# A change to a kernel

A Trainium2 kernel in raw Bass. Each change is traced through the code before it is run; then its result is given, and at the end why.

## The inputs

From the reference program:

~~~python
D_MODEL = 2048
BATCH = 1
SEQ = 256
DEPTH = 2
N_MIXERS = 2
POOL_WINDOWS = (2, 4, 8, 16)
N_POOL_GROUPS = 4
POOL_GROUP_DIM = D_MODEL // N_POOL_GROUPS
ATTN_PATTERNS = ((128, 1), (512, 4), (2048, 16))
N_ATTN_GROUPS = 3
HEAD_DIM = 128
N_SLOTS = 8
GROUP_WIDTH = N_SLOTS * HEAD_DIM
QKV_WIDTH = 3 * N_ATTN_GROUPS * GROUP_WIDTH
BLOCK = 128
N_TOTAL_HEADS = N_ATTN_GROUPS * N_SLOTS
D_FF = 4 * D_MODEL
LN_EPS = 1e-5
DEEPNORM_ALPHA = (2 * DEPTH) ** 0.25
DEEPNORM_BETA = (8 * DEPTH) ** -0.25
N_POOL_LAYERS = (DEPTH + 1) // 2
N_ATTN_LAYERS = DEPTH // 2
DEPTH_2 = 1
MIX_WIDTH = D_MODEL
SSM_WIDTH = MIX_WIDTH // 2
SSM_GROUP = 16
SSM_GROUPS = SSM_WIDTH // SSM_GROUP
SSM_STATE = 64
DT_MIN = 1e-3
DT_MAX = 1e-1
QK_NOPE_DIM = 128
QK_ROPE_DIM = 64
V_HEAD_DIM = 128
MLA_WIDTH = MIX_WIDTH - SSM_WIDTH
MLA_HEADS = MLA_WIDTH // V_HEAD_DIM
Q_LORA_RANK = D_MODEL // 4
KV_LORA_RANK = D_MODEL // 8
ROPE_THETA = 10000.0
Q_BLOCK = 128
CONV_WIDTH = 3
RMS_EPS = 1e-6
def setup_inputs(seed=0):
    out = dict(first_inputs(seed))
    for name, value in second_inputs(seed + 1).items():
        if name != "x":
            out[name + "_2"] = value
    return out
def setup_inputs(seed=0):
    import zlib
    import numpy as np
    out = dict(_drawn_inputs(seed))
    spreads = {}
    factors = {'attn_norm_w_2': 3.322,
     'ssm_lambda_re_2': 200.0,
     'ssm_lambda_im_2': 32.088,
     'ssm_log_dt_2': 35.856,
     'ssm_b_re_2': 44.576,
     'ssm_b_im_2': 45.088,
     'ssm_c_re_2': 44.448,
     'ssm_c_im_2': 44.68,
     'ssm_b_glu_2': 3.357}
    for name, (base, spread) in spreads.items():
        noise = np.random.default_rng([zlib.crc32(name.encode()), seed]).standard_normal(out[name].shape)
        drawn = base * np.exp(spread * noise) if base else spread * noise
        out[name] = __import__('jax').numpy.asarray(drawn.astype(out[name].dtype))
    for name, factor in factors.items():
        out[name] = (out[name] * factor).astype(out[name].dtype)
    return out
~~~

## The kernel

This version passes the check below. Parts that the changes do not touch are left out, as marked.

~~~python
from contextlib import ExitStack
import concourse.bass as bass
from concourse import mybir
F32 = mybir.dt.float32
F32R = mybir.dt.float32r
I32 = mybir.dt.int32
ALU = mybir.AluOpType
ACT = mybir.ActivationFunctionType
AX = mybir.AxisListType
P = 128
T = 256
D = 2048
DT = D // P
# ... lines 14 to 16 left out
SLOTS = 4
CW = 2048
# ... lines 19 to 28 left out
PAD = 16
STEP = 4
ROUND = 8
# ... lines 32 to 38 stand in the diff
QUAD, N_QUADS = {}, 0
for _name, _n in STAGES:
    QUAD[_name] = N_QUADS
# ... lines 42 to 62 left out
FEAT, N_FEAT = {}, 0
# ... lines 64 to 68 left out
CONST, N_CONST = {}, 0
# ... lines 70 to 107 left out
        self.eng, self.sem, self.n, self.it, self.per = eng, sem, 0, None, 0
# ... lines 109 to 111 left out
    def settle(self):
        if self.it is None:
            self.eng.wait_ge(self.sem, self.n)
        else:
            self.eng.wait_ge(self.sem, self.it * self.per + self.n)
    def enter(self, it, per):
        self.it, self.per, self.start = it, per, self.n
    def leave(self, times):
        assert self.n - self.start == self.per, (self.n - self.start, self.per)
        self.it = None
        self.n = self.start + self.per * times
def build(nc, x_t, x_rows, gain_rows, weights, ssm_compact, ssm_skip, features, consts, dist_table, ssm_lam, positions, out):
    with ExitStack() as ctx:
        def sem(name):
            return ctx.enter_context(nc.semaphore(name))
        def sb(name, shape, dt=F32, scope=ctx):
            return scope.enter_context(nc.sbuf_tensor(name, shape, dt))
        feat = sb("feat", [P, N_FEAT])
        const = sb("const", [P, N_CONST])
# ... lines 131 to 140 left out
        lam = sb("lam", [P, 3, 32])
        par = sb("par", [P, 7, 32])
# ... lines 143 to 145 left out
        c_pow = sb("c_pow", [P, 3, STEP + 1, 32])
        z_pow = sb("z_pow", [P, 3, STEP, 32])
        rope_wave = sb("rope_wave", [P, T])
        sb("spare", [P, T])
        pos_i = rope_wave[:].bitcast(I32)
# ... lines 151 to 154 left out
        raw = sb("raw", [P, SLOTS, CW])
        whi = sb("whi", [P, SLOTS, CW], F32R)
        wlo = sb("wlo", [P, SLOTS, CW], F32R)
# ... lines 158 to 163 left out
        x_in = at("x_in", 32, [P, DT, T])
# ... lines 165 to 240 left out
        def wait_used(eng, q, s=SLOTS - 1):
            eng.wait_ge(chunk_used, q * SLOTS + (SLOTS + s + 1))
# ... lines 243 to 246 left out
        def fcol(name, i):
            return feat[:, bass.ds(FEAT[name] + i, 1)]
        def ccol(name, a=0, n=None, rows=P):
            n = dict(CONSTS)[name] - a if n is None else n
            return const[0:rows, CONST[name] + a:CONST[name] + a + n]
# ... lines 252 to 260 stand in the diff
            sem(n) for n in ("tail_done", "tok_var", "tok_std", "tok_xc", "tok_turned", "tok_y", "x_scaled", "row_used"))
        rows_landed = {n: sem("rows_landed_" + n) for n in ("mix0", "mlp0", "mix1", "mlp1", "final")}
        rows_biased, rows_squared, first_rstd = sem("rows_biased"), sem("rows_squared"), sem("first_rstd")
        block_free = sem("block_free")
        down_free = sem("down_free")
        tile_summed = sem("tile_summed")
        rows_made, rows_staged, rows_turned = sem("rows_made"), sem("rows_staged"), sem("rows_turned")
        hidden_ready, hidden_hi, hidden_lo = sem("hidden_ready"), sem("hidden_hi"), sem("hidden_lo")
        conv_start, conv_done, sig_ready = sem("conv_start"), sem("conv_done"), sem("sig_ready")
        pad_ready, summed, pooled, pooled_hi, pooled_lo = (sem(n) for n in ("pad_ready", "summed", "pooled", "pooled_hi", "pooled_lo"))
        y_hi, y_lo, powers_ready = sem("y_hi"), sem("y_lo"), sem("powers_ready")
        norm_sq, norm_var, norm_std, norm_y, norm_hi, norm_lo = (
            sem(n) for n in ("norm_sq", "norm_var", "norm_std", "norm_y", "norm_hi", "norm_lo"))
        qk_summed, v_ready = sem("qk_summed"), sem("v_ready")
        scores_done, shift_ready, exp_done, prob_ready = sem("scores_done"), sem("shift_ready"), sem("exp_done"), sem("prob_ready")
        turned, turned_copied, head_done, head_hi, head_lo = (sem(n) for n in ("turned", "turned_copied", "head_done", "head_hi", "head_lo"))
        compact_landed, skip_landed, job_ready, job_turned, job_lags, job_copied, lags_copied, inner_ready, tables_stored, inner_stored = (
            sem(n) for n in ("compact_landed", "skip_landed", "job_ready", "job_turned", "job_lags", "job_copied", "lags_copied",
                             "inner_ready", "tables_stored", "inner_stored"))
        drive_landed = [sem(f"drive_landed{i}") for i in range(3)]
        read_landed, fill_free = sem("read_landed"), sem("fill_free")
        angles_ready, trig_ready, table_ready = sem("angles_ready"), sem("trig_ready"), sem("table_ready")
        drive_done, state_copied, scan_done, scan_rest_done, y_done, y_ready = (
            sem(n) for n in ("drive_done", "state_copied", "scan_done", "scan_rest_done", "y_done", "y_ready"))
        ssm_sq, ssm_var, ssm_root, ssm_high, ssm_low, y_other = (sem(n) for n in ("ssm_sq", "ssm_var", "ssm_root", "ssm_high", "ssm_low", "y_other"))
        gelu_sq, gelu_arg, gelu_sig, gelu_ready, gelu_hi_ready, gelu_lo_ready, glu_sig, gated = (
            sem(n) for n in ("gelu_sq", "gelu_arg", "gelu_sig", "gelu_ready", "gelu_hi_ready", "gelu_lo_ready", "glu_sig", "gated"))
        m_q, m_q_copied, m_kv_copied, k_wave_ready, rope_done, rope_ready, m_score, m_shift, m_exp, m_prob, m_turned, m_pt, m_out, m_out_copied = (
            sem(n) for n in ("m_q", "m_q_copied", "m_kv_copied", "k_wave_ready", "rope_done", "rope_ready", "m_score", "m_shift", "m_exp", "m_prob",
                             "m_turned", "m_pt", "m_out", "m_out_copied"))
        act_steps, dve_steps, pool_steps = sem("act_steps"), sem("dve_steps"), sem("pool_steps")
# ... lines 292 to 358 left out
        def copy_y(op, hf, n, rest):
            a, k = n // 4, n % 4
            banks, tiles = (slice(4, 6), slice(0, 4)) if hf == 0 else (slice(6, 7), slice(4, 6)) if rest else (slice(7, 8), slice(6, 8))
            src = ps[32 * k:32 * k + 32, banks, :].rearrange("p n (c a x) -> p (n c) a x", c=2, a=4)[:, :, a].rearrange(
                "p c (j b) -> p c j b", j=ROUND)
            dst = y_mix[32 * a:32 * a + 32, tiles, :].rearrange("p c (b j k) -> p c k j b", j=ROUND, k=STEP)[:, :, k]
            return op(dst, src, *rest)
        @block.sync
        def _(sp):
            def load(q, s, width=CW):
# ... lines 369 to 385 stand in the diff
            def load_quads(q0, q1, widths=(CW,) * 4):
                with sp.Fori(q0, q1) as q:
# ... lines 388 to 392 left out
                        load(QUAD["attn"] + i, s, ATTN_WIDTHS[i % 3][s])
            def load_row(name):
# ... lines 395 to 408 stand in the diff
            sp.wait_ge(y_lo, 4)
            wait_used(sp, QUAD["pool_group"])
# ... lines 411 to 414 left out
            sp.wait_ge(tables_stored, 48 + 48 * JOBS)
            sp.wait_ge(inner_stored, 16 + 16 * JOBS)
            load_row("mlp0_g")
            load_attn(2, 8)
            sp.wait_ge(row_used, 1)
# ... lines 420 to 422 left out
            wait_used(sp, QUAD["attn_out"] + 1)
# ... lines 424 to 438 left out
            sp.wait_ge(norm_lo, LO0["attn2"] + 8)
# ... lines 440 to 442 left out
            sp.wait_ge(drive_done, 2)
            load_drive(3)
            load_mixer(10, 15)
            sp.wait_ge(drive_done, 8)
            load_read(0)
            load_mixer(15, 18)
            sp.wait_ge(y_done, 1)
# ... lines 450 to 452 left out
            sp.wait_ge(norm_lo, LO0["ffn2"] + 8)
# ... lines 454 to 456 left out
            for tt in range(2):
                for h in range(2):
                    c = slice(1024 * h, 1024 * h + 1024)
                    sp.wait_ge(tok_y, 4 * tt + 2 * h + 2)
                    sp.dma_start(ov[:, tt, c], out_rows[:, tt, c]).then_inc(out_landed, 16)
            sp.wait_ge(out_landed, 64)
        @block.scalar
        def _(act):
            step = Steps(act, act_steps)
            def hi1(q, s, width=CW):
                act.wait_ge(landed[s], q * 16 + 16)
                act.wait_ge(chunk_used, q * SLOTS + (s + 1))
                act.activation(whi[:, s, 0:width], raw[:, s, 0:width], ACT.Copy).then_inc(hi_ready, 1)
            def hi4(q, widths=(CW,) * 4):
                for s in range(SLOTS):
                    hi1(q, s, widths[s])
# ... lines 473 to 552 left out
            def table_out(j, last=False):
# ... lines 554 to 556 left out
                act.activation(drive_out[:].rearrange("p e r c -> p (e r c)"), ps[:, 2, :], ACT.Copy).then_inc(job_copied, 1)
# ... lines 558 to 566 left out
                for r in range(2):
                    ins = act.dma_start(read_dram[pairs, :, r * P:r * P + P].rearrange("e p c -> p e c"),
                                        c_wide[:, :, r, 1:STEP + 1, :].rearrange("p e k c -> p e (k c)")).then_inc(tables_stored, 16)
# ... lines 570 to 574 left out
            def mlp(name, tables=False):
# ... lines 576 to 582 left out
                def split(g, last=False):
# ... lines 584 to 586 left out
                    act.activation(last_hi[:] if last else hid_hi[:], hid[:], ACT.Copy).then_inc(hidden_hi, 1)
# ... lines 588 to 600 left out
                hi4(q0 + 2 * n - 2)
# ... lines 602 to 606 left out
                    hi1(q0 + 2 * n - 1, s)
                if tables:
                    inner_store(n - 2)
# ... lines 610 to 641 stand in the diff
                act.mul(resid[:, tt, :], resid[:, tt, :], ALPHA).then_inc(resid_ready, 1)
            act.wait_ge(pad_ready, 1)
            def copy_u(b):
                wait_used(act, b)
                if b == 0:
                    for i in (0, 2):
                        ins = act.activation(u_pad[:, 0, i:i + 2, PAD:PAD + T], ps[:, 2 * i:2 * i + 2, 0:T], ACT.Copy)
                    ins.then_inc(block_free, 1)
                else:
                    act.activation(u_pad[:, b, :, PAD:PAD + T], block_ps(b % 2), ACT.Copy).then_inc(block_free, 1)
            def pooled_high(g):
# ... lines 653 to 655 left out
                act.activation(pool_hi[g % 3][:], win_a[:, :, PAD:PAD + T] if (4 - g) % 2 else win_b[:, :, PAD:PAD + T],
                               ACT.Copy).then_inc(pooled_hi, 1)
            def mixed_high(g):
                grp = 3 - g
# ... lines 660 to 672 stand in the diff
            hi1(2, 3)
            copy_u(1)
            for tt in range(2):
# ... lines 676 to 683 stand in the diff
            copy_u(2)
            g0 = QUAD["pool_group"]
            hi1(g0, 0)
# ... lines 687 to 690 left out
            hi1(g0, 3)
            pooled_high(3)
            mixed_high(0)
# ... lines 694 to 702 stand in the diff
            def copy_v(h):
                wait_used(act, QUAD["attn"] + 3 * h)
                act.activation(v_rows[:, h % 2].rearrange("p g t d -> p t g d"), ps[:, 0:2, 0:V_ROW].rearrange("p t (g d) -> p t g d", d=HD),
                               ACT.Copy).then_inc(v_ready, 1)
            def copy_turned(h):
                act.wait_ge(turned, h + 1)
                act.activation(prob_t[:], ps[:, 4:7, 0:384], ACT.Copy).then_inc(turned_copied, 1)
            def copy_head(h):
                act.wait_ge(head_done, h + 1)
                act.activation(heads_hi[:, bass.ds(h, 1), :].rearrange("p a t -> p (a t)"), half(7, 0), ACT.Copy).then_inc(head_hi, 1)
# ... lines 713 to 748 left out
            def square_root(tt):
                act.wait_ge(rows_squared, tt + 1)
                act.activation(row_std[:, tt:tt + 1], row_square[:, tt:tt + 1], ACT.Sqrt, scale=1.0 / D, bias=ccol("rms_eps")).then_inc(tok_std, 1)
# ... lines 752 to 757 left out
            for nb in range(4):
                act.activation(row_block(xn, 0, nb), row_block(resid, 0, nb), ACT.Copy, scale=row_rstd[:, 0:1]).then_inc(tok_xc, 1)
# ... lines 760 to 910 left out
            def conv_first(g, half_):
# ... lines 912 to 914 left out
                for nt in range(4):
                    i = g * 4 + (half_ * (FF2 // P) + nt)
                    ins = act.activation(conv[:, 4 * half_ + nt, :], up_sum[:, half_, nt, :], ACT.Identity,
                                         scale=fcol("ffn_conv_w_2", i + 2 * (2 * FF2 // P)), bias=fcol("ffn_conv_b_2", i))
# ... lines 919 to 948 left out
        def _(dve):
# ... lines 950 to 954 left out
            def lo4(q, widths=(CW,) * 4):
                for s in range(SLOTS):
                    lo1(q, s, widths[s])
# ... lines 958 to 1097 left out
            def mlp(name):
                q0, h0 = QUAD[name], HIDDEN[name]
                n = FF // HID
                def split(g, hi=hid_hi, lo=hid_lo):
                    dve.wait_ge(hidden_hi, g + (h0 + 1))
                    dve.tensor_tensor(lo[:], hid[:], hi[:].bitcast(F32), ALU.subtract).then_inc(hidden_lo, 1)
# ... lines 1104 to 1115 left out
            dve.sem_inc(lo_ready, SLOTS)
# ... lines 1117 to 1120 left out
            def op(out_, a, b_, o):
                step(dve.tensor_tensor(out_, a, b_, o))
                step.settle()
            def reduce_angle(out_, angle, tmp, turns, quarter, right):
                def ts(o, a, s1, s2, o1, o2=ALU.bypass):
                    step(dve.tensor_scalar(o, a, s1, s2, o1, o2) if s2 is not None else dve.tensor_scalar(o, a, s1, None, o1))
                    step.settle()
                two_pi = TWO_PI
                c1 = 6.28125
                c2 = 0.0019350051879882812
                c3 = two_pi - c1 - c2
                magic = 12582912.0
                ts(tmp, angle, turns, quarter, ALU.mult, ALU.add)
                ts(tmp, tmp, magic, None, ALU.add)
                ts(tmp, tmp, magic, None, ALU.subtract)
                for n, c in enumerate((c1, c2, c3)):
                    step(dve.scalar_tensor_tensor(out=out_, in0=tmp, scalar=-c, in1=angle if n == 0 else out_, op0=ALU.mult, op1=ALU.add))
                    step.settle()
                ts(out_, out_, right, None, ALU.add)
                ts(out_, out_, 3.1415925, -3.1415925, ALU.min, ALU.max)
            def x_low_first(p):
                a = slice(4 * p, 4 * p + 4)
                dve.wait_ge(x_hi_ready, p + 1)
                dve.tensor_tensor(xlo[:, a, :], x_in[:, a, :], xhi[:, a, :].bitcast(F32), ALU.subtract).then_inc(x_lo_ready, 1)
            x_low_first(0)
            for s in range(SLOTS):
                dve.wait_ge(piece_hi, s + 1)
                dve.tensor_tensor(wlo[:, s, 0:512], raw[:, s, 0:512], whi[:, s, 0:512].bitcast(F32), ALU.subtract).then_inc(piece_lo, 1)
            lr, li, dt = lam[:, 0, :], lam[:, 1, :], par[:, 0, :]
            for p in range(1, 4):
                x_low_first(p)
                c = slice(512 * p, 512 * p + 512)
                for s in range(SLOTS):
                    if p < 3:
                        dve.wait_ge(piece_hi, 4 * p + s + 1)
                    else:
# ... lines 1157 to 1203 stand in the diff
                times(dve, step, tmp, c_pow[:, 0, k, :], c_pow[:, 2, k, :], c_pow[:, 0, k - 1, :], c_pow[:, 2, k - 1, :], a_re, a_im, na_im)
            def factor_power(k):
                times(dve, step, tmp, z_pow[:, 0, k, :], z_pow[:, 1, k, :], z_pow[:, 0, k + 1, :], z_pow[:, 1, k + 1, :], a_re, a_im, na_im)
            def pooled_mean(g):
                dve.wait_ge(summed, g + 1)
                res = (win_a if (4 - g) % 2 else win_b)[:, :, PAD:PAD + T]
                dve.scalar_tensor_tensor(out=res, in0=res, scalar=1.0 / POOL_WINDOWS[3 - g], in1=u_pad[:, g, :, PAD:PAD + T],
                                         op0=ALU.mult, op1=ALU.subtract).then_inc(pooled, 1)
            def pooled_low(g):
                dve.wait_ge(pooled_hi, g + 1)
                res = win_a if (4 - g) % 2 else win_b
                dve.tensor_tensor(pool_lo[g % 3][:], res[:, :, PAD:PAD + T], pool_hi[g % 3][:].bitcast(F32),
                                  ALU.subtract).then_inc(pooled_lo, 1)
# ... lines 1217 to 1224 left out
            def mixed_low(g):
                grp = 3 - g
                dve.wait_ge(y_hi, g + 1)
                dve.tensor_tensor(xlo[:, 4 * grp:4 * grp + 4, :], u_pad[:, g, :, PAD:PAD + T],
# ... lines 1229 to 1267 stand in the diff
            mixed_low(0)
            mixed_out(1)
            mixed_low(1)
            mixed_out(2)
            mixed_low(2)
            mixed_out(3)
# ... lines 1274 to 1281 stand in the diff
            mlp("mlp0")
            tail("mlp0", mlp_tail("mlp0"), down_free, UNITS["mlp0"] + 120, y_x, QUAD["attn"], ATTN_WIDTHS[0])
            def shift(h):
                dve.wait_ge(scores_done, h + 1)
                for g in range(N_GROUPS):
                    step(dve.scalar_tensor_tensor(
                        out=score[:, g, :], in0=dist[:, g, :],
                        scalar=const[:, bass.ds(h + (CONST["slope"] + g * N_HEADS), 1)],
                        in1=ps[:, 4 + g, 0:384], op0=ALU.mult, op1=ALU.add))
# ... lines 1291 to 1301 left out
            def head_low(h):
                dve.wait_ge(head_hi, h + 1)
                dve.tensor_tensor(heads_lo[:, bass.ds(h, 1), :].rearrange("p a t -> p (a t)"), half(7, 0),
                                  heads_hi[:, bass.ds(h, 1), :].rearrange("p a t -> p (a t)").bitcast(F32), ALU.subtract).then_inc(head_lo, 1)
            def sum_qk(h, n):
                wait_used(dve, QUAD["attn"] + 3 * h + 1 + n // 4, n % 4)
                dve.tensor_reduce(qk_t[:, n // 2, n % 2, :], ps[:, QK_BANK[n], :].rearrange("p (h t) -> p t h", h=2), axis=AX.X,
                                  op=ALU.add).then_inc(qk_summed, 1)
# ... lines 1310 to 1330 left out
            dve.wait_ge(dist_landed, 16)
# ... lines 1332 to 1545 left out
            def group(g, q, q_up, adds, last=False):
# ... lines 1547 to 1561 left out
                def split(hi, lo):
                    dve.wait_ge(hidden_hi, g + (h0 + 1))
                    dve.tensor_tensor(lo[:], hid[:], hi[:].bitcast(F32), ALU.subtract).then_inc(hidden_lo, 1)
# ... lines 1565 to 1600 left out
            close_stats(1, True)
            finish_rows(1)
        @block.gpsimd
# ... lines 1604 to 1610 stand in the diff
                pool.wait_ge(block_free, 2 + g + 1)
                src, shift = u_pad[:, g], 1
                bufs = (win_a, win_b)
# ... lines 1614 to 1630 left out
            pool.sem_inc(inner_stored, 16)
            pool.sem_inc(tables_stored, 48)
            pool.sem_inc(job_copied, 1)
            pool.sem_inc(lags_copied, 1)
            pool.wait_ge(table_ready, 1)
            step.settle()
            with pool.Fori(0, JOBS) as j:
# ... lines 1638 to 1661 left out
                pool.sem_inc(job_ready, 1)
                pool.wait_ge(lags_copied, j + 2)
                pool.wait_ge(skip_landed, j * 16 + 16)
                pool.tensor_tensor(inner_out[:], inner_out[:], lag_out[:], ALU.add).then_inc(inner_ready, 1)
                step.leave(JOBS)
            tmp, c_last = par[:, 0, :], (c_pow[:, 0, STEP, :], c_pow[:, 2, STEP, :])
# ... lines 1668 to 1689 left out
            for hf in range(2):
                first = 16 * hf + SCAN_DVE
# ... lines 1692 to 1703 left out
        def _(pe):
# ... lines 1705 to 1825 left out
            def down(q, u, hidden, between=None):
                pe.wait_ge(hidden_lo, hidden)
                for s in range(SLOTS):
# ... lines 1829 to 1834 left out
                    ins.then_inc(chunk_used, 1)
            def down_last(q, u, hidden, hi, lo, tables=False, between=None):
                pe.wait_ge(hidden_lo, hidden)
                for tt in range(2):
                    if tt and tables:
                        ssm_tables(JOBS - 1)
                    for s in range(SLOTS):
# ... lines 1842 to 1847 left out
                        rows_tile(ps[:, 4 + s, :], s, tt, range(4), hi, lo, True, True).then_inc(chunk_used if tt else tail_done, 1)
# ... lines 1849 to 1863 left out
            def mlp(name, other, tables=False):
# ... lines 1865 to 1870 left out
                first = "mix" + name[-1]
                def turn_other():
                    pe.wait_ge(down_free, other)
                    turn_x(first, resid, 1)
                def turn_next():
                    pe.wait_ge(job_copied, JOBS + 1)
                    pe.wait_ge(lags_copied, JOBS + 1)
                    turn_x("mlp0", resid, 0)
                pe.wait_ge(block_free, b0 + 2)
# ... lines 1880 to 1886 stand in the diff
                rest(n - 2)
                down_last(q0 + 2 * n - 1, UNITS[name] + 8 * (n - 1), h0 + n, last_hi, last_lo, tables, turn_next if tables else None)
            pe.wait_ge(ones_ready, 1)
            for _ in range(WARM):
                pe.matmul(half(7, 0)[:, 0:P], ones[:], ones[:], start=True, stop=True)
            for p in range(4):
                for s in range(SLOTS):
# ... lines 1894 to 1896 left out
                    if p < 3:
                        pe.wait_ge(piece_hi, 4 * p + s + 1)
                    else:
                        pe.wait_ge(hi_ready, s + 1)
# ... lines 1901 to 1904 left out
                    for k in ks:
                        pe.matmul(o, whi[:, s, k * P:k * P + P], xlo[:, k, :], start=False, stop=False)
                    if p < 3:
                        pe.wait_ge(piece_lo, 4 * p + s + 1)
                    else:
                        chunk(0, s)
                    for k in ks:
# ... lines 1912 to 1917 stand in the diff
                b = BLOCK["pool_group"] + g
                pe.wait_ge(pooled_lo, g + 1)
# ... lines 1920 to 1923 left out
                ins.then_inc(chunk_used, 1)
            q, u = QUAD["pool_out"], UNITS["pool_out"]
            def pool_rows(n, tt, s):
                return rows_tile(down_ps(n)[:, tt, :], s, tt, range(12 - 4 * s, 16 - 4 * s), xhi, xlo, s == 0, s == 3)
            for nb in range(3):
                pe.wait_ge(down_free, u + 2 * nb - 2)
                for s in range(SLOTS):
# ... lines 1931 to 1934 left out
                    pool_rows(nb, 1, s).then_inc(chunk_used, 1)
            pe.wait_ge(down_free, u + 4)
            for s in range(SLOTS):
                chunk(q + 3, s)
# ... lines 1939 to 1945 stand in the diff
                    turn_x("mix0", resid, 0)
            mlp("mlp0", u + 8, True)
# ... lines 1948 to 1950 left out
            def v_part(h, j):
# ... lines 1952 to 1962 left out
                ins.then_inc(chunk_used, 1)
# ... lines 1964 to 2286 left out
def pack_weights(i):
    import numpy as np
    def columns(w, kts=DT):
        n = CW // kts
        return w.reshape(kts, P, -1, n).transpose(2, 1, 0, 3).reshape(-1, P, CW)
    def rows(w):
        return w.reshape(-1, 4, P, w.shape[1] // 512, 512).transpose(0, 3, 2, 1, 4).reshape(-1, P, CW)
    def mlp(up, down):
        u, d = columns(up).reshape(-1, 4, P, CW), rows(down).reshape(-1, 4, P, CW)
        parts = [rows(up[:, 0:512])]
        for g in range(len(u) - 1):
            parts += [u[g + 1], d[g]]
        return np.concatenate(parts + [d[-1]])
    def ffn(up, down):
        u, d = columns(up).reshape(2, -1, 4, P, CW), rows(down).reshape(-1, 4, P, CW)
        n = len(d)
        parts = [rows(up[:, 0:512]), u[1, 0]]
        for g in range(n - 1):
            parts += [u[0, g + 1], u[1, g + 1], d[g]]
        return np.concatenate(parts + [d[-1]])
# ... lines 2307 to 2313 stand in the diff
    attn = np.zeros((N_HEADS, 3, 4, P, CW), np.float32)
    v = qkv[:, :, 2].reshape(N_HEADS, N_GROUPS, P, 4, 4, HD).transpose(0, 3, 2, 4, 1, 5)
    attn[:, 0, :, :, 0:4 * V_ROW] = v.reshape(N_HEADS, 4, P, 4 * V_ROW)
    attn[:, 1] = qkv[:, 0:2, 0:2].reshape(N_HEADS, 4, P, CW)
    attn[:, 2, 0:2] = qkv[:, 2, 0:2]
    parts += [attn.reshape(-1, P, CW), blocks(i["attn_w_out"][0])[[0, 2, 1, 3, 4, 5, 6, 7]], mlp(i["mlp_w_up"][1], i["mlp_w_down"][1])]
    w = i["w_in_2"][0]
    mla = np.zeros((N_HEADS, P, CW), np.float32)
# ... lines 2322 to 2331 left out
def pack_ssm(i):
# ... lines 2333 to 2341 left out
    return (compact.reshape(P, JOBS, 2, 64).transpose(1, 0, 2, 3).reshape(JOBS, P, 128),
            skip.reshape(JOBS, 2, P, P).transpose(0, 2, 1, 3).reshape(JOBS, P, 2 * P))
def kernel(**inputs):
# ... lines 2345 to 2347 left out
    i = {k: np.asarray(v) for k, v in inputs.items()}
    lam = np.stack([i["ssm_lambda_re_2"].reshape(32, P), i["ssm_lambda_im_2"].reshape(32, P),
                    np.repeat(i["ssm_log_dt_2"].reshape(64), 64).reshape(32, P)])
# ... lines 2351 to 2357 stand in the diff
        "weights": pack_weights(i),
        "ssm_compact": compact,
        "ssm_skip": skip,
        "features": np.concatenate([i[n].reshape(-1, P) for n, _ in FEATURES]).T,
        "consts": consts,
        "dist_table": dist,
        "ssm_lam": lam.transpose(2, 0, 1),
        "positions": i["positions_2"].reshape(T),
# ... lines 2366 to 2373 left out
~~~

## The check

Each version is built for the chip and then run in the instruction-level simulator with its race detector on. The run must end, and the outputs must be finite and agree with the reference within bounds. A version can fail by a data race, a semaphore race, a deadlock, NaN or inf, wrong values, a read of memory that it has not written, or a refusal by the build. The simulator fills memory that was never written with NaN and refuses most reads of bytes that still belong to an earlier tile.

## Change 1, to the kernel above

~~~diff
--- before.py
+++ after.py
@@ -32,7 +32,7 @@
 PAIRS = 32
 JOBS = 16
 SCAN_DVE = 12
-WARM = 14
+WARM = 20
 TWO_PI = 6.283185307179586
 STAGES = (("pool_in", 4), ("pool_group", 1), ("pool_out", 4), ("mlp0", 32), ("attn", 24), ("attn_out", 2),
           ("mlp1", 32), ("mixer", 11), ("ffn", 33))
@@ -252,9 +252,10 @@
         landed = [sem(f"landed{i}") for i in range(SLOTS)]
         hi_ready, lo_ready, chunk_used = sem("hi_ready"), sem("lo_ready"), sem("chunk_used")
         x_landed = [sem(f"x_landed{i}") for i in range(4)]
-        piece_landed = [sem(f"piece_landed{i}") for i in range(5)]
-        piece_hi, piece_lo, next_landed = sem("piece_hi"), sem("piece_lo"), sem("next_landed")
-        table_landed, dist_landed, lam_landed, out_landed = sem("table_landed"), sem("dist_landed"), sem("lam_landed"), sem("out_landed")
+        piece_landed = [sem(f"piece_landed{i}") for i in range(4)]
+        quarter_used = sem("quarter_used")
+        piece_hi, piece_lo, next_landed = sem("piece_hi"), sem("piece_lo"), [sem(f"next_landed{i}") for i in range(3)]
+        const_landed, feat_landed, dist_landed, lam_landed, out_landed = sem("const_landed"), sem("feat_landed"), sem("dist_landed"), sem("lam_landed"), sem("out_landed")
         ones_ready = sem("ones_ready")
         x_hi_ready, x_lo_ready, resid_landed, resid_ready = sem("x_hi_ready"), sem("x_lo_ready"), sem("resid_landed"), sem("resid_ready")
         tail_done, tok_var, tok_std, tok_xc, tok_turned, tok_y, x_scaled, row_used = (
@@ -369,17 +370,17 @@
                 sp.wait_ge(lo_ready, q * SLOTS + (s + 1))
                 sp.dma_start(raw[:, s, 0:width],
                              weights[bass.ds(q * SLOTS + s, 1), :, 0:width].rearrange("a p c -> p (a c)")).then_inc(landed[s], 16)
-            xv = x_t.rearrange("(n p) t -> p n t", p=P)
+            def quarter(q, p, s0, s1):
+                return raw[:, s0:s1, 512 * p:512 * p + 512], weights[q * SLOTS + p, :, 512 * s0:512 * s1].rearrange("p (a c) -> p a c", c=512)
             def load_piece(p, s0, s1, landed_):
-                c = slice(512 * p, 512 * p + 512)
-                sp.dma_start(raw[:, s0:s1, c], weights[s0:s1, :, c].rearrange("a p c -> p a c")).then_inc(landed_, 16)
+                sp.dma_start(*quarter(0, p, s0, s1)).then_inc(landed_, 16)
             for p in range(4):
-                sp.dma_start(x_in[:, 4 * p:4 * p + 4, :], xv[:, 4 * p:4 * p + 4, :]).then_inc(x_landed[p], 16)
+                sp.dma_start(x_in[:, 4 * p:4 * p + 4, :], x_t[p].rearrange("p (n t) -> p n t", t=T)).then_inc(x_landed[p], 16)
                 if p == 0:
-                    load_piece(0, 1, 2, piece_landed[1])
-                    load_piece(0, 2, 4, piece_landed[2])
+                    load_piece(0, 0, 2, piece_landed[0])
+                    load_piece(0, 2, 4, piece_landed[1])
                 elif p < 3:
-                    load_piece(p, 0, 4, piece_landed[p + 2])
+                    load_piece(p, 0, 4, piece_landed[p + 1])
                 else:
                     for s in range(SLOTS):
                         load_piece(3, s, s + 1, landed[s])
@@ -395,14 +396,15 @@
                 sp.dma_start(row[name][:], gain_rows[ROWS[name]].partition_broadcast(P)).then_inc(rows_landed[name[:-2]], 16)
             for p in range(3):
                 sp.wait_ge(piece_lo, 4 * p + 4)
-                c = slice(512 * p, 512 * p + 512)
-                sp.dma_start(raw[:, :, c], weights[SLOTS:2 * SLOTS, :, c].rearrange("a p c -> p a c")).then_inc(next_landed, 16)
+                sp.dma_start(*quarter(1, p, 0, SLOTS)).then_inc(next_landed[p], 16)
             for s in range(SLOTS):
                 sp.wait_ge(lo_ready, SLOTS + s + 1)
-                sp.dma_start(raw[:, s, 1536:CW], weights[SLOTS + s:SLOTS + s + 1, :, 1536:CW].rearrange("a p c -> p (a c)")).then_inc(landed[s], 16)
-            sp.dma_start(const[:], consts).then_inc(table_landed, 16)
-            sp.dma_start(feat[:], features).then_inc(table_landed, 16)
+                sp.dma_start(*quarter(1, 3, s, s + 1)).then_inc(landed[s], 16)
+            sp.dma_start(const[:], consts).then_inc(const_landed, 16)
             load_quads(2, 3)
+            sp.dma_start(feat[:], features).then_inc(feat_landed, 16)
+            sp.dma_start(lam[:], ssm_lam).then_inc(lam_landed, 16)
+            sp.dma_start(pos_i, positions.partition_broadcast(P)).then_inc(lam_landed, 16)
             sp.dma_start(dist[:].rearrange("p g c -> p (g c)"), dist_table).then_inc(dist_landed, 16)
             sp.dma_start(resid[:], x_rows.rearrange("(a p) c -> p a c", p=P)).then_inc(resid_landed, 16)
             load_quads(3, QUAD["mlp0"] + 2)
@@ -610,32 +612,31 @@
                     row_sqrt(name, 0, "ln_eps")
                     table_out(n - 1, True)
                     inner_store(n - 1)
-            act.dma_start(raw[:, 0, 0:512], weights[0:1, :, 0:512].rearrange("a p c -> p (a c)")).then_inc(piece_landed[0], 16)
             def x_high(p):
                 act.wait_ge(x_landed[p], 16)
                 act.activation(xhi[:, 4 * p:4 * p + 4, :], x_in[:, 4 * p:4 * p + 4, :], ACT.Copy).then_inc(x_hi_ready, 1)
             x_high(0)
             for s in range(SLOTS):
-                act.wait_ge(piece_landed[min(s, 2)], 16)
+                act.wait_ge(piece_landed[s // 2], 16)
                 act.activation(whi[:, s, 0:512], raw[:, s, 0:512], ACT.Copy).then_inc(piece_hi, 1)
-                if s == 0:
-                    act.dma_start(lam[:], ssm_lam).then_inc(lam_landed, 16)
-                    act.dma_start(pos_i, positions.partition_broadcast(P)).then_inc(lam_landed, 16)
             for p in range(1, 4):
                 x_high(p)
                 c = slice(512 * p, 512 * p + 512)
                 if p < 3:
-                    act.wait_ge(piece_landed[p + 2], 16)
+                    act.wait_ge(piece_landed[p + 1], 16)
                 for s in range(SLOTS):
                     if p == 3:
                         act.wait_ge(landed[s], 16)
                     act.activation(whi[:, s, c], raw[:, s, c], ACT.Copy).then_inc(piece_hi if p < 3 else hi_ready, 1)
-                if p == 1:
-                    act.wait_ge(lam_landed, 32)
-                    act.activation(par[:, 0, :], lam[:, 2, :], ACT.Exp).then_inc(trig_ready, 1)
-                elif p == 2:
-                    act.wait_ge(angles_ready, 1)
-                    act.activation(par[:, 1, :], par[:, 1, :], ACT.Exp).then_inc(trig_ready, 1)
+            for p in range(3):
+                c = slice(512 * p, 512 * p + 512)
+                act.wait_ge(next_landed[p], 16)
+                act.wait_ge(quarter_used, p + 1)
+                act.activation(whi[:, :, c], raw[:, :, c], ACT.Copy).then_inc(piece_hi, 1)
+            for s in range(SLOTS):
+                act.wait_ge(landed[s], 32)
+                act.wait_ge(chunk_used, SLOTS + s + 1)
+                act.activation(whi[:, s, 1536:CW], raw[:, s, 1536:CW], ACT.Copy).then_inc(hi_ready, 1)
             load_compact(0)
             def scale_resid(tt):
                 act.wait_ge(resid_landed, 16)
@@ -660,13 +661,8 @@
                 act.wait_ge(block_free, 2 + BLOCK["pool_group"] + g + 1)
                 act.activation(xhi[:, 4 * grp:4 * grp + 4, :], u_pad[:, g, :, PAD:PAD + T], ACT.Copy).then_inc(y_hi, 1)
                 hi1(QUAD["pool_out"], g)
-            act.wait_ge(next_landed, 48)
-            hi4(1)
             copy_u(0)
             hi1(2, 0)
-            act.wait_ge(angles_ready, 3)
-            act.activation(par[:, 2, :], par[:, 2, :], ACT.Sin)
-            act.activation(par[:, 3, :], par[:, 3, :], ACT.Sin).then_inc(trig_ready, 1)
             hi1(2, 1)
             pooled_high(0)
             hi1(2, 2)
@@ -676,8 +672,6 @@
                 scale_resid(tt)
             hi1(3, 0)
             hi1(3, 1)
-            act.wait_ge(angles_ready, 4)
-            act.activation(rope_wave[:], rope_wave[:], ACT.Sin, scale=ccol("sign")).then_inc(trig_ready, 1)
             pooled_high(1)
             hi1(3, 2)
             hi1(3, 3)
@@ -694,9 +688,20 @@
             mixed_high(1)
             mixed_high(2)
             mixed_high(3)
-            for b in range(1, 4):
-                hi4(QUAD["pool_out"] + b)
-            act.wait_ge(table_landed, 32)
+            act.wait_ge(lam_landed, 32)
+            act.activation(par[:, 0, :], lam[:, 2, :], ACT.Exp).then_inc(trig_ready, 1)
+            hi4(QUAD["pool_out"] + 1)
+            act.wait_ge(angles_ready, 1)
+            act.activation(par[:, 1, :], par[:, 1, :], ACT.Exp).then_inc(trig_ready, 1)
+            act.wait_ge(angles_ready, 3)
+            act.activation(par[:, 2, :], par[:, 2, :], ACT.Sin)
+            act.activation(par[:, 3, :], par[:, 3, :], ACT.Sin).then_inc(trig_ready, 1)
+            hi4(QUAD["pool_out"] + 2)
+            act.wait_ge(angles_ready, 4)
+            act.activation(rope_wave[:], rope_wave[:], ACT.Sin, scale=ccol("sign")).then_inc(trig_ready, 1)
+            hi4(QUAD["pool_out"] + 3)
+            act.wait_ge(const_landed, 16)
+            act.wait_ge(feat_landed, 16)
             tail("mix0", "ln_eps", y_x, QUAD["mlp0"])
             mlp("mlp0", True)
             tail("mlp0", "ln_eps", y_x, QUAD["attn"], ATTN_WIDTHS[0])
@@ -1157,47 +1162,54 @@
                         dve.wait_ge(hi_ready, s + 1)
                     dve.tensor_tensor(wlo[:, s, c], raw[:, s, c], whi[:, s, c].bitcast(F32),
                                       ALU.subtract).then_inc(piece_lo if p < 3 else lo_ready, 1)
-                if p == 1:
-                    dve.wait_ge(lam_landed, 32)
-                    dve.wait_ge(trig_ready, 1)
-                    op(par[:, 1, :], lr, dt, ALU.mult)
-                    dve.sem_inc(angles_ready, 1)
-            lo4(1)
-            op(par[:, 4, :], li, dt, ALU.mult)
-            reduce_angle(par[:, 2, :], par[:, 4, :], par[:, 5, :], 1.0 / TWO_PI, 0.0, 0.0)
-            dve.sem_inc(angles_ready, 1)
-            reduce_angle(par[:, 3, :], par[:, 4, :], par[:, 5, :], 1.0 / TWO_PI, 0.25, TWO_PI / 4)
-            dve.sem_inc(angles_ready, 1)
+            for p in range(3):
+                c = slice(512 * p, 512 * p + 512)
+                dve.wait_ge(piece_hi, 12 + p + 1)
+                dve.tensor_tensor(wlo[:, :, c], raw[:, :, c], whi[:, :, c].bitcast(F32), ALU.subtract)
+            for s in range(SLOTS):
+                dve.wait_ge(hi_ready, SLOTS + s + 1)
+                dve.tensor_tensor(wlo[:, s, 1536:CW], raw[:, s, 1536:CW], whi[:, s, 1536:CW].bitcast(F32), ALU.subtract).then_inc(lo_ready, 1)
             lo1(2, 0)
-            dve.wait_ge(trig_ready, 3)
             a_re, na_im, z_re, nz_im, z_im = c_pow[:, 0, 1, :], c_pow[:, 2, 1, :], *(z_pow[:, i, STEP - 1, :] for i in range(3))
             n_re, den, a_im = (par[:, i, :] for i in (4, 5, 6))
             tmp = par[:, 0, :]
-            op(a_re, par[:, 1, :], par[:, 3, :], ALU.mult)
-            op(a_im, par[:, 1, :], par[:, 2, :], ALU.mult)
-            step(dve.tensor_scalar(n_re, a_re, 1.0, None, ALU.subtract))
-            step.settle()
-            op(den, lr, lr, ALU.mult)
-            op(tmp, li, li, ALU.mult)
-            op(den, den, tmp, ALU.add)
-            op(z_re, n_re, lr, ALU.mult)
-            op(tmp, a_im, li, ALU.mult)
-            op(z_re, z_re, tmp, ALU.add)
-            op(z_im, a_im, lr, ALU.mult)
-            op(tmp, n_re, li, ALU.mult)
-            op(z_im, z_im, tmp, ALU.subtract)
-            step(dve.reciprocal(den, den))
-            step.settle()
-            op(z_re, z_re, den, ALU.mult)
-            op(z_im, z_im, den, ALU.mult)
-            step(dve.tensor_scalar(nz_im, z_im, -1.0, None, ALU.mult))
-            step(dve.tensor_scalar(na_im, a_im, -1.0, None, ALU.mult))
-            step.settle()
+            def first_angles():
+                dve.wait_ge(trig_ready, 1)
+                op(par[:, 1, :], lr, dt, ALU.mult)
+                dve.sem_inc(angles_ready, 1)
+                op(par[:, 4, :], li, dt, ALU.mult)
+                reduce_angle(par[:, 2, :], par[:, 4, :], par[:, 5, :], 1.0 / TWO_PI, 0.0, 0.0)
+                dve.sem_inc(angles_ready, 1)
+                reduce_angle(par[:, 3, :], par[:, 4, :], par[:, 5, :], 1.0 / TWO_PI, 0.25, TWO_PI / 4)
+                dve.sem_inc(angles_ready, 1)
+            def parameters():
+                dve.wait_ge(trig_ready, 3)
+                op(a_re, par[:, 1, :], par[:, 3, :], ALU.mult)
+                op(a_im, par[:, 1, :], par[:, 2, :], ALU.mult)
+                step(dve.tensor_scalar(n_re, a_re, 1.0, None, ALU.subtract))
+                step.settle()
+                op(den, lr, lr, ALU.mult)
+                op(tmp, li, li, ALU.mult)
+                op(den, den, tmp, ALU.add)
+                op(z_re, n_re, lr, ALU.mult)
+                op(tmp, a_im, li, ALU.mult)
+                op(z_re, z_re, tmp, ALU.add)
+                op(z_im, a_im, lr, ALU.mult)
+                op(tmp, n_re, li, ALU.mult)
+                op(z_im, z_im, tmp, ALU.subtract)
+                step(dve.reciprocal(den, den))
+                step.settle()
+                op(z_re, z_re, den, ALU.mult)
+                op(z_im, z_im, den, ALU.mult)
+                step(dve.tensor_scalar(nz_im, z_im, -1.0, None, ALU.mult))
+                step(dve.tensor_scalar(na_im, a_im, -1.0, None, ALU.mult))
+                step.settle()
             rope_tmp, rope_angle = std[:], rstd[:]
             def rope_angles():
                 step(dve.tensor_copy(rope_angle, pos_i))
                 step.settle()
-                dve.wait_ge(table_landed, 32)
+                dve.wait_ge(const_landed, 16)
+                dve.wait_ge(lam_landed, 32)
                 step(dve.tensor_scalar(rope_angle, rope_angle, ccol("freq"), None, ALU.mult))
                 step.settle()
             def step_power(k):
@@ -1229,39 +1241,24 @@
                                   xhi[:, 4 * grp:4 * grp + 4, :].bitcast(F32), ALU.subtract).then_inc(y_lo, 1)
                 lo1(QUAD["pool_out"], g)
             g0 = QUAD["pool_group"]
-            rope_angles()
             lo1(2, 1)
             pooled_mean(0)
             lo1(2, 2)
             pooled_low(0)
-            reduce_angle(rope_wave[:], rope_angle, rope_tmp, ccol("turns"), ccol("quarter"), ccol("right"))
-            dve.sem_inc(angles_ready, 1)
             lo1(2, 3)
             lo1(3, 0)
-            step(dve.memset(c_pow[:, 0, 0, :], 1.0))
-            step(dve.memset(c_pow[:, 2, 0, :], 0.0))
-            step_power(2)
-            step_power(3)
             lo1(3, 1)
             pooled_mean(1)
-            step_power(4)
-            step(dve.tensor_scalar(c_pow[:, 1], c_pow[:, 0], -1.0, None, ALU.mult))
             lo1(3, 2)
             pooled_low(1)
-            factor_power(2)
             lo1(3, 3)
-            factor_power(1)
-            factor_power(0)
             lo1(g0, 0)
-            step(dve.tensor_scalar(z_pow[:, 2], z_pow[:, 1], -1.0, None, ALU.mult))
-            step.settle()
-            dve.sem_inc(table_ready, 1)
             lo1(g0, 1)
             pooled_mean(2)
             lo1(g0, 2)
             pooled_low(2)
             lo1(g0, 3)
-            dve.wait_ge(table_landed, 32)
+            dve.wait_ge(feat_landed, 16)
             pooled_mean(3)
             mixed_out(0)
             pooled_low(3)
@@ -1274,8 +1271,26 @@
             mixed_low(3)
             dve.wait_ge(resid_ready, 2)
             q, u = QUAD["pool_out"], UNITS["pool_out"]
+            first_angles()
             for nb in range(3):
                 lo4(q + nb + 1)
+                if nb == 0:
+                    rope_angles()
+                    reduce_angle(rope_wave[:], rope_angle, rope_tmp, ccol("turns"), ccol("quarter"), ccol("right"))
+                    dve.sem_inc(angles_ready, 1)
+                elif nb == 1:
+                    parameters()
+                    step(dve.memset(c_pow[:, 0, 0, :], 1.0))
+                    step(dve.memset(c_pow[:, 2, 0, :], 0.0))
+                    for k in range(2, STEP + 1):
+                        step_power(k)
+                    step(dve.tensor_scalar(c_pow[:, 1], c_pow[:, 0], -1.0, None, ALU.mult))
+                else:
+                    for k in range(STEP - 2, -1, -1):
+                        factor_power(k)
+                    step(dve.tensor_scalar(z_pow[:, 2], z_pow[:, 1], -1.0, None, ALU.mult))
+                    step.settle()
+                    dve.sem_inc(table_ready, 1)
                 wait_used(dve, q + nb)
                 add_block(nb, 4 + 2 * (nb % 2), down_free, 2, u + 2 * nb + 2)
             tail("mix0", [(3, (6, 7), (q + 3, 3), TAIL["pool_out"] + 1)], down_free, u + 6, y_x, QUAD["mlp0"])
@@ -1604,7 +1619,7 @@
         def _(pool):
             step = Steps(pool, pool_steps)
             pool.wait_ge(pad_ready, 1)
-            pool.wait_ge(table_landed, 32)
+            pool.wait_ge(const_landed, 16)
             for g in range(4):
                 grp = 3 - g
                 w = POOL_WINDOWS[grp]
@@ -1880,7 +1895,7 @@
                 rows_first(first, q0, 512, turn_other)
                 wide_second(first, q0 + 1, w0)
                 if tables:
-                    pe.wait_ge(table_landed, 32)
+                    pe.wait_ge(const_landed, 16)
                 with pe.Fori(0, n - 2) as g:
                     rest(g)
                     wide_block(g * 2 + (q0 + 3), g * 4 + (w0 + 5), g + 2 if tables else None)
@@ -1912,6 +1927,8 @@
                         ins = pe.matmul(o, wlo[:, s, k * P:k * P + P], xhi[:, k, :], start=False, stop=k == DT - 1)
                     if p == 3:
                         ins.then_inc(chunk_used, 1)
+                    elif s == SLOTS - 1:
+                        ins.then_inc(quarter_used, 1)
             for b in range(1, 4):
                 quad_block(b, b % 2, b + 1)
             for g in range(4):
@@ -1939,7 +1956,7 @@
                 ins = pool_rows(3, 0, s)
             ins.then_inc(tail_done, 1)
             pe.wait_ge(block_free, 2 + BLOCK["mlp0"])
-            pe.wait_ge(table_landed, 32)
+            pe.wait_ge(const_landed, 16)
             for s in range(SLOTS):
                 pool_rows(3, 1, s).then_inc(chunk_used, 1)
                 if s == 1:
@@ -2307,7 +2324,10 @@
     def blocks(w):
         return w.reshape(-1, 4, P, w.shape[1] // 512, 512).transpose(3, 0, 2, 1, 4).reshape(-1, P, CW)
     pool_out = i["pool_w_out"][0].reshape(4, 512, D)[::-1].reshape(D, D)
-    parts = [columns(i["pool_w_in"][0]).reshape(4, 4, P, CW)[::-1].reshape(-1, P, CW),
+    first = columns(i["pool_w_in"][0]).reshape(4, 4, P, CW)[::-1].copy()
+    for b in range(2):
+        first[b] = first[b].reshape(SLOTS, P, 4, 512).transpose(2, 1, 0, 3).reshape(4, P, CW)
+    parts = [first.reshape(-1, P, CW),
              np.concatenate([rows(i["pool_w_group"][0, 3 - g]) for g in range(4)]),
              blocks(pool_out), mlp(i["mlp_w_up"][0], i["mlp_w_down"][0])]
     qkv = columns(i["attn_w_qkv"][0]).reshape(3, N_GROUPS, N_HEADS, P, CW).transpose(2, 1, 0, 3, 4)
@@ -2351,7 +2371,7 @@
     compact, skip = pack_ssm(i)
     consts, dist = shape_constants()
     arrays = {
-        "x_t": i["x"][0].T,
+        "x_t": i["x"][0].T.reshape(4, 4, P, T).transpose(0, 2, 1, 3).reshape(4, P, 4 * T),
         "x_rows": i["x"][0],
         "gain_rows": np.stack([i["ln_mix_g"][0], i["ln_mix_b"][0], i["ln_mlp_g"][0], i["ln_mlp_b"][0], i["ln_mix_g"][1], i["ln_mix_b"][1],
                                i["ln_mlp_g"][1], i["ln_mlp_b"][1], i["final_norm_w_2"]]),
~~~

### Trace

1. Inventory, in diff order.
- `WARM` 14 to 20: PE warm-up into `half(7, 0)`.
- Semaphores: `piece_landed` 5 to 4, new `quarter_used`, `next_landed` becomes a list of 3, `table_landed` splits into `const_landed` and `feat_landed`.
- SP: `quarter` reads repacked weights for quads 0 and 1; `x_t[p]` replaces `xv`; `lam`, `pos_i` and `feat` load after `load_quads(2, 3)`.
- ACT: slot 0, `lam` and `pos_i` DMAs removed; quad 1 split per quarter; Exp/Sin moved into the pool_out stage.
- DVE: quad 1 low halves per quarter; SSM parameters become `first_angles` and `parameters`, called in pool_out.
- Pool, PE: waits on `const_landed` only; PE increments `quarter_used`.
- Host: `first[b]` repacked for b = 0, 1; `x_t` reshaped to (4, P, 1024).

2. Warm-up and semaphore budget. Six more matmuls take the same operands with `start=True, stop=True`, on one queue, so only time changes. The net new semaphores are -1 + 1 + 2 + 1 = 3; the printed declarations come to about 140, against the 256 on the core, of which some are reserved. There is likely room.

3. Does the host packing match `quarter`? Old `first[b][s, row, 512p+c]` is reshaped to [s, row, p, c] and transposed by (2, 1, 0, 3) to [p, row, s, c], then flattened: new[p, row, 512s+c]. `weights[q * SLOTS + p, :, 512 * s0:512 * s1]` split by c=512 gives [row, a=s, c], and the destination is `raw[:, s0:s1, 512p:512p+512]`. For q=1, p=3, s=2 the source is weights[7, :, 1024:1536] and the destination raw[:, 2:3, 1536:2048]; both are [128, 1, 512]. The transposed reshape must copy before assignment, so the in-place update does not overwrite its own source. Quads 2 and up keep the old layout and the old `load`. For `x_t`, x.T is reshaped [p, n, row, t], transposed to [p, row, n, t], and read as "p (n t) -> p n t" into `x_in[:, 4p:4p+4, :]`. The values agree.

4. Quad 0 landing counts. p=0: slots 0–1 raise `piece_landed[0]`, slots 2–3 raise `[1]`; ACT waits `piece_landed[s // 2]`, giving 0, 0, 1, 1. p=1 uses [2] and p=2 uses [3] on both sides. p=3 uses `landed[s]` at 16. Each of these has one DMA, so no partial counts of two DMAs mix.

5. Could quad 1 overwrite `raw` early? SP waits `piece_lo` 4, 8, 12 before quarters 0, 1, 2; each DVE subtraction had waited for ACT's `piece_hi`, so both readers are done. For quarter 3, SP waits `lo_ready` 5+s. `dve.sem_inc(lo_ready, SLOTS)` supplies the base 4, so 5 means quad 0 slot 0. `landed[s]` then goes 16 to 32 with its second DMA issued after the first was consumed. That holds.

6. Could ACT overwrite `whi` under the PE? ACT waits `next_landed[p]` and `quarter_used` p+1. PE attaches that increment to the last matmul of s=3 in piece p; the Trainium skill's TensorE page says matmuls start and complete in program order, so all four slots' reads are covered. The columns k*P for that piece are the quarter's 512 columns: `ks` itself is in left-out lines, but the pre-change code already ran piece p on only quarter p's data. DVE's old read of `whi` precedes via `piece_lo`, SP and the DMA. For quarter 3, ACT waits `chunk_used` 5+s: `wait_used(q, s)` is 4q+4+s+1, so q=0 gives exactly 5+s.

7. DVE for quad 1. `piece_hi` is 12 after three pieces of four; ACT's next increments make 13, 14, 15, and DVE waits 12+p+1 = 13, 14, 15. The `wlo` overwrite inherits ACT's `quarter_used` wait. The last quarter waits `hi_ready` 5..8, which only quad 1's slots produce. The p<3 subtractions carry no increment; are they published? The later `lo_ready` increments come from DVE instructions behind them in a strict FIFO, so PE's `chunk(1, s)` and SP's `load(2, s)` (waiting 9+s) come after them. `lo_ready` ends at 12, `hi_ready` at 8 and `landed` at 32, which are the values `hi1(2, 0)` (48 after the next load, `chunk_used` 9) expects. The 3-D `whi[:, :, c]` operands are [128, 4, 512] in SBUF, legal for both engines.

8. Start-up cycle? ACT issues all quad 0 high halves before waiting on `quarter_used`; PE pieces need only those and DVE's low halves, which DVE issues before waiting for `piece_hi` 13. No cycle.

9. `lam` and `pos_i` reads. The two DMAs share `lam_landed`, but ACT waits the full 32 before the first Exp. DVE reads `lam` in `first_angles` after `trig_ready` 1, which is behind that wait. Suspicion: `rope_angles` does `tensor_copy(rope_angle, pos_i)` before its own `dve.wait_ge(lam_landed, 32)`. Is it unordered? `first_angles()` stands ahead of the nb loop, and `dve.wait_ge(trig_ready, 1)` follows ACT's wait on 32. The copy is ordered after the landing, the late wait being redundant.

10. Angle handshake. DVE raises `angles_ready` to 1, 2, 3 in `first_angles`, and 4 at nb=0. ACT: Exp on `par[:, 1]` after 1, making `trig_ready` 2; Sins after 3, making 3; rope Sin after 4. `parameters` waits 3 at nb=1 and only then overwrites par 0, 4, 5, 6. `ccol("sign")` is read by ACT before its own const wait, but `angles_ready` 4 follows DVE's `const_landed` wait in `rope_angles`.

11. Cycle through the pool_out stage? ACT: Exp, hi4(q+1), angles 1, angles 3, hi4(q+2), angles 4, hi4(q+3). DVE: `first_angles` needs only trig 1; nb=0 lo4(q+1), then angles 4 before add_block; nb=1 lo4(q+2), trig 3 already issued; nb=2 lo4(q+3). hi4(q+3) needs PE done with q+2, which needs `down_free` u+2 from the nb=0 add_block: reachable. SP queues lam ahead of `load_quads(3, ...)` and behind only quad 2, whose condition is quad 1's low halves. `table_ready` is raised at nb=2, ahead of `tail`, and Pool's wait for it comes after its windows. It advances.

12. Power order. `parameters` settles before the memsets; k = 2, 3, 4 keeps the old sequence, and (2, 3) stood back to back before with the same dependence. Factors 2, 1, 0 likewise; the final `z_pow[:, 2]` is settled before `table_ready`. `lr`, `li`, `dt`, `tmp` are not rebound in the printed lines between definition and call.

13. Split table waits. DVE waits `feat_landed` before `mixed_out`, ACT before `tail`. PE's const waits stand where the table waits stood. Pool waits only for const; lines 1611–1630 are left out, so whether its windows read `feat` is not shown. Later Pool work follows `table_ready`, hence DVE's feat wait.

14. `std` and `rstd` as rope scratch now live during pool_out rather than quad 2. Their allocation and overlays are left out; no printed pool_out line uses either name.

15. Weighing. Every printed count, layout and order closes. The riskiest new access is ACT's `whi[:, :, c]` overwrite for quad 1, closed by `act.wait_ge(quarter_used, p + 1)`; next is the early `pos_i` copy, closed by `trig_ready` 1. Residual doubt rests in the unseen overlays of `std`/`rstd` and Pool's unseen reads. The forecast is a pass.

Verdict before the run: it passes the check (chance of passing: 85 in 100).

### Result

The version passed the check.

## Why change 1 passed

A near version failed with a semaphore race:

~~~text
SemaphoreRace: Activation (I-778) waits for semaphore $118 next_landed >= 16, which can be met by SP (I-146) (incremented it to 16) and also by SP (I-150) (incremented it to 48): on hardware the wait may pass after either.
~~~

From that version to this one:

~~~diff
--- before.py
+++ after.py
@@ -255,5 +255,5 @@
         piece_landed = [sem(f"piece_landed{i}") for i in range(4)]
         quarter_used = sem("quarter_used")
-        piece_hi, piece_lo, next_landed = sem("piece_hi"), sem("piece_lo"), sem("next_landed")
+        piece_hi, piece_lo, next_landed = sem("piece_hi"), sem("piece_lo"), [sem(f"next_landed{i}") for i in range(3)]
         const_landed, feat_landed, dist_landed, lam_landed, out_landed = sem("const_landed"), sem("feat_landed"), sem("dist_landed"), sem("lam_landed"), sem("out_landed")
         ones_ready = sem("ones_ready")
@@ -397,5 +397,5 @@
             for p in range(3):
                 sp.wait_ge(piece_lo, 4 * p + 4)
-                sp.dma_start(*quarter(1, p, 0, SLOTS)).then_inc(next_landed, 16)
+                sp.dma_start(*quarter(1, p, 0, SLOTS)).then_inc(next_landed[p], 16)
             for s in range(SLOTS):
                 sp.wait_ge(lo_ready, SLOTS + s + 1)
@@ -631,5 +631,5 @@
             for p in range(3):
                 c = slice(512 * p, 512 * p + 512)
-                act.wait_ge(next_landed, 16 * p + 16)
+                act.wait_ge(next_landed[p], 16)
                 act.wait_ge(quarter_used, p + 1)
                 act.activation(whi[:, :, c], raw[:, :, c], ACT.Copy).then_inc(piece_hi, 1)
~~~

The easiest place to break is quad 1's arrival in `raw`. The diff makes ACT consume it per quarter, where the earlier kernel waited once for the whole total with `act.wait_ge(next_landed, 48)`. SP issues the three quarter loads without waiting for one another to land: before each it waits only for `piece_lo` at 4, 8 and 12. All three can be in flight together.

In this version each load raises its own semaphore, `.then_inc(next_landed[p], 16)`, and ACT waits `act.wait_ge(next_landed[p], 16)`. Only that quarter's DMA can meet that wait.

The near version kept one semaphore, with `act.wait_ge(next_landed, 16 * p + 16)`. Its message says the wait for 16 can be met by SP (I-146) and also by SP (I-150), which took the count to 48; likely these are the first and last quarter loads. The DMA page of the Trainium skill gives the rule: engines finish independently, so increments of two DMAs in flight on one semaphore can fill the count before the earlier one has landed. ACT could then copy a quarter still partly stale.

The overwrite of `whi` is a separate risk, closed by `act.wait_ge(quarter_used, p + 1)`.

On a chip. No chip run of this version is shown, and a pass in the simulator leaves that open.

The trace in hindsight. The forecast was right. Steps 5, 6 and 7 decided the ordering: `piece_lo` 4, 8, 12 before the loads, `quarter_used` p+1 before the overwrite, `piece_hi` 13, 14, 15 before the subtractions. These recount correctly. One detail is false: step 13 says lines 1611–1630 are left out, but 1611–1613 (Pool's `block_free` wait, `src` and `bufs`) are printed and only 1614–1630 are left out; the forecast did not rest on it.

The trace's weak place is the one the near version broke. Step 4 checks shared counts for quad 0 only ("no partial counts of two DMAs mix"); step 6 quotes `next_landed[p]` but never asks why it must be a list.

Steps 13 and 14 left Pool's unseen reads and the overlays of `std`/`rstd` open; the pass settles them in the simulator only. Step 6 leaned on left-out `ks` lines.

To carry over. When one wait for the total of several DMAs is split into a wait per DMA, check that each DMA still possibly in flight with another has its own semaphore, since a partial count on a shared one does not say which DMA landed.
